# A change to a kernel

A Trainium2 kernel in Tile for eight cores. Each change is traced through the code before it is run; then its result is given, and at the end why.

## The inputs

From the reference program:

~~~python
D_MODEL = 1024
BATCH = 1
SEQ = 512
DEPTH = 1
HEAD_DIM = 64
BRANCH_WIDTH = D_MODEL // 2
N_BRANCHES = 4
Q_BLOCK = 128
FOX_HEADS = BRANCH_WIDTH // HEAD_DIM
LRU_BLOCKS = 8
LRU_BLOCK_DIM = BRANCH_WIDTH // LRU_BLOCKS
CONV_WIDTH = 4
LRU_C = 8.0
NSA_HEADS = BRANCH_WIDTH // HEAD_DIM
NSA_KV_HEADS = 2
NSA_GROUP = NSA_HEADS // NSA_KV_HEADS
NSA_KV_WIDTH = NSA_KV_HEADS * HEAD_DIM
CMP_BLOCK = 32
CMP_STRIDE = 16
CMP_HIDDEN = 2 * HEAD_DIM
SLC_BLOCK = 64
SLC_TOPK = 16
SLC_LOCAL = 2
SLC_FORCE_SCORE = 1e6
WINDOW = 512
SG_CHUNK = 128
SG_GROUPS = 8
SG_GROUP_DIM = BRANCH_WIDTH // SG_GROUPS
NORM_EPS = 1e-6
NEG_INF = -1e30
kernel_name = "hybrid_fox_rglru_nsa_sgmlp_block"
~~~

## The kernel

This version passes the check below.

~~~python
from concourse import mybir, bass
G = [list(range(8))]
ALL = ("core_a", "core_b", "hbm")
BF = mybir.dt.bfloat16
F32 = mybir.dt.float32
ACT = mybir.ActivationFunctionType
OP = mybir.AluOpType
AX = mybir.AxisListType
EPS = 1e-6
NEG = -1e30
C = dict(qa=0, ka=512, va=1024, fa=1536, ga=1544, xb=2056, gb=2568, qc=3080, kcc=3592, vcc=3720,
         ksc=3848, vsc=3976, kwc=4104, vwc=4232, gate=4360, gc=4384, ud=4896, vd=5408, gd=5920, mg=6432)
def input_shard_spec():
    return {
        "b_forget": (None, ALL),
        "conv_w": (None, None, ALL),
        "conv_b": (None, ALL),
        "w_rg_a": (None, ALL, None, None),
        "b_rg_a": (None, ALL),
        "w_rg_x": (None, ALL, None, None),
        "b_rg_x": (None, ALL),
        "lru_lambda": (None, ALL),
        "ln_v_g": (None, ALL),
        "w_spatial": (None, ALL, None, None),
        "b_spatial": (None, ALL, None),
        "w_branch": (None, None, None, ALL),
    }
def kernel(tc, ins, outs):
    nc = tc.nc
    out = outs[0]
    act = nc.scalar.activation
    V, P, PE = nc.vector, nc.gpsimd, nc.tensor
    LNEXP, EXPTANH, GELU = "natural_log_exp_and_others", "exp_and_others", "gelu_and_others"
    from contextlib import ExitStack
    with ExitStack() as es:
        ET = mybir.EngineType
        es.enter_context(tc.manual_schedule(engines={ET.Activation, ET.DVE, ET.Pool, ET.PE}))
        pool = es.enter_context(tc.sbuf_pool(name="sb", bufs=1))
        rot = es.enter_context(tc.sbuf_pool(name="rot", bufs=2))
        zp = es.enter_context(tc.psum_pool(name="zp", bufs=2))
        sp = es.enter_context(tc.psum_pool(name="sp", bufs=3))
        tp = es.enter_context(tc.psum_pool(name="tp", bufs=2))
        yp = es.enter_context(tc.psum_pool(name="yp", bufs=1))
        def T(shape, dt, name):
            return pool.tile(shape, dt, name=name)
        def Z(name="z"):
            return zp.tile([128, 512], F32, name="z")
        col = lambda ap: ap.rearrange("(p o) -> p o", o=1)
        aset = nc.scalar.preload_act_table_set
        xs = T([128, 4, 1024], BF, "xs")
        xv = ins["x"][0].rearrange("(t p) d -> p t d", p=128)
        aset(LNEXP)
        gR = T([8, 128], BF, "gR")
        nc.sync.dma_start(out=gR[:], in_=ins["norm_g"][0].rearrange("(k d) -> k d", d=128))
        for t in range(4):
            nc.sync.dma_start(out=xs[:, t, :], in_=xv[:, t, :])
        pid = nc.sync.partition_id()
        grp = pid // 4
        wv = ins["w_in"][0].rearrange("(k p) c -> p k c", p=128)
        def seg(tile, off, name, idx=None):
            base = C[name]
            src = wv[:, :, base:base + 512] if idx is None else wv[:, :, base:base + 128]
            i = pid if idx is None else idx
            nc.sync.dma_start(out=tile[:, :, off:off + 64], in_=src[:, :, bass.ds(i * 64, 64)])
        q4 = pid % 4
        wE = T([128, 8, 128], BF, "wE")
        nc.sync.dma_start(out=wE[:, :, 0:64], in_=wv[:, :, C["kcc"]:C["kwc"] + 128][:, :, bass.ds((q4 + (q4 * 3) // 8) * 128 + grp * 64, 64)])
        seg(wE, 64, "xb")
        wA = T([128, 8, 128], BF, "wA"); seg(wA, 0, "qa"); seg(wA, 64, "qc")
        wK = T([128, 8, 164], BF, "wK"); seg(wK, 0, "vd"); seg(wK, 68, "va")
        nc.sync.dma_start(out=wK[:, :, 132:164], in_=wv[:, :, C["vsc"]:C["vwc"] + 128][:, :, bass.ds((q4 // 2) * 256 + (q4 % 2) * 32 + grp * 64, 32)])
        wg24 = T([128, 8, 24], BF, "wg24")
        nc.sync.dma_start(out=wg24[:], in_=wv[:, :, C["gate"]:C["gate"] + 24])
        wf8 = T([128, 8, 8], BF, "wf8")
        nc.sync.dma_start(out=wf8[:], in_=wv[:, :, C["fa"]:C["fa"] + 8])
        wB = T([128, 8, 128], BF, "wB"); seg(wB, 0, "ka"); seg(wB, 64, "ud")
        w1 = T([128, 8, 128], BF, "w1")
        for h, w in enumerate(("cmp_k_w1", "cmp_v_w1")):
            nc.sync.dma_start(out=w1[64 * h:64 * h + 64], in_=ins[w][0].rearrange("(s d) h -> d s h", d=64)[:, bass.ds(q4 * 8, 8), :])
        posT = T([128, 8], BF, "posT")
        for h in range(2):
            nc.sync.dma_start(out=posT[64 * h:64 * h + 64, :], in_=ins["cmp_pos"][0].rearrange("s d -> d s")[:, bass.ds(q4 * 8, 8)])
        w2 = T([128, 128], BF, "w2")
        nc.sync.dma_start(out=w2[:, 0:64], in_=ins["cmp_k_w2"][0])
        nc.sync.dma_start(out=w2[:, 64:128], in_=ins["cmp_v_w2"][0])
        wsp = T([128, 128], BF, "wsp")
        nc.sync.dma_start(out=wsp[:], in_=ins["w_spatial"][0, 0])
        bsp = T([1, 128], BF, "bsp")
        nc.sync.dma_start(out=bsp[:], in_=ins["b_spatial"][0, 0:1, :])
        knr = T([32, 64], BF, "knr")
        nc.sync.dma_start(out=knr[:], in_=ins["kn_c"][0:1, :].broadcast_to([32, 64]))
        lng = T([128, 64], BF, "lng")
        nc.sync.dma_start(out=lng[:], in_=ins["ln_v_g"][0:1, :].broadcast_to([128, 64]))
        wD = T([128, 8, 128], BF, "wD")
        wC = T([128, 8, 128], BF, "wC")
        def load_dc():
            V.memset(wD[0:1, 0, 0:1], 0.0)
            seg(wD, 0, "gb")
            seg(wD, 64, "gd")
            seg(wC, 0, "ga")
            seg(wC, 64, "gc")
        wM = {}
        def load_m(n, gate=True):
            t = T([128, 8, 128], BF, f"wM{n}")
            if gate:
                V.memset(t[0:1, 0, 0:1], 0.0)
            b = C["mg"] + n * 1024
            nc.sync.dma_start(out=t[:], in_=wv[:, :, b:b + 1024][:, :, bass.ds(pid * 128, 128)])
            wM[n] = t
        wb = T([128, 4, 4, 128], BF, "wb")
        def load_wb():
            V.memset(wb[0:1, 0, 0, 0:1], 0.0)
            nc.sync.dma_start(out=wb[:].rearrange("p n j c -> p n (j c)"),
                              in_=ins["w_branch"][0].rearrange("n (p j) c -> p n (j c)", j=4))
        quarter = pid % 4
        wo = T([128, 8, 256], BF, "wo")
        xsl = T([128, 256], BF, "xsl")
        wo8 = T([128, 8, 128], BF, "wo8")
        xs8 = T([128, 2, 128], BF, "xs8")
        def load_wo():
            V.memset(wo[0:1, 0, 0:1], 0.0)
            wov = ins["w_out"][0].rearrange("(k p) c -> p k c", p=128)
            nc.sync.dma_start(out=wo[:], in_=wov[:, :, bass.ds(quarter * 256, 256)])
            nc.sync.dma_start(out=xsl[:], in_=ins["x"][0][256:512, :][bass.ds((pid // 4) * 128, 128), bass.ds(quarter * 256, 256)])
            nc.sync.dma_start(out=wo8[:], in_=wov[:, :, bass.ds(pid * 128, 128)])
            nc.sync.dma_start(out=xs8[:], in_=ins["x"][0][0:256, :].rearrange("(t p) c -> p t c", p=128)[:, :, bass.ds(pid * 128, 128)])
        pidv = nc.vector.partition_id()
        q4v = pidv % 4
        zer = T([128, 512], BF, "zer")
        V.memset(zer[:], 0.0)
        ident = T([128, 128], BF, "ident")
        P.memset(ident[:], 1.0)
        P.affine_select(out=ident[:], in_=ident[:], pattern=[[-1, 128]], compare_op=OP.is_equal, fill=0.0,
                        base=0, channel_multiplier=1)
        c_eps = T([128, 1], F32, "c_eps")
        V.memset(c_eps[:], EPS)
        c_one = T([128, 1], F32, "c_one")
        V.memset(c_one[:], 1.0)
        c_tiny = T([128, 1], F32, "c_tiny")
        V.memset(c_tiny[:], 1e-35)
        ones3 = T([2, 128], BF, "ones3")
        V.memset(ones3[:], -1.0)
        c_nh = T([128, 1], F32, "c_nh")
        V.memset(c_nh[:], -0.5)
        fsel = T([64, 4], F32, "fsel")
        V.memset(fsel[:], 0.0)
        V.memset(fsel[:, 2:4], 1.0)
        flag = T([64, 4], F32, "flag")
        kvall = T([64, 8, 512], BF, "kvall")
        vall = T([128, 8, 128], BF, "vall")
        bsta = T([128, 8, 24], F32, "bsta")
        hall = T([128, 8, 62], F32, "hall")
        ybdall = T([128, 2, 4, 512], BF, "ybdall")
        yacall = [T([128, 2, 4, 256], BF, f"yacall{h}") for h in range(2)]
        mTs = {1: T([128, 8, 128], BF, "mT1")}
        yall2 = [T([128, 4, 128], BF, f"yall2{q}") for q in range(2)]
        mT2 = [T([128, 8, 128], BF, f"mT2{q}") for q in range(2)]
        fall2 = [T([128, 8, 128], BF, f"fall2{q}") for q in range(2)]
        fall = {1: T([128, 8, 256], BF, "fall1")}
        cc = es.enter_context(tc.collective(replica_groups=G, sems=15,
                                            shared_outs=[t[:] for t in (kvall, vall, bsta, hall, ybdall, *yacall, mTs[1], fall[1], *yall2, *mT2, *fall2)]))
        sems = list(cc.sems)
        def send(dst, srcs, **kw):
            sem = sems.pop(0)
            for d, s_ in srcs:
                cc.remote_dma_broadcast_einops(d, s_, remote_sem=sem, **kw)
            cc.wait_inc(sem, 16 * len(srcs), acquire=[dst])
        bones = T([128, 128], BF, "bones")
        P.memset(bones[:], 0.0)
        P.memset(bones[0:64, 0:64], 1.0 / 64)
        P.memset(bones[64:128, 64:128], 1.0 / 64)
        ld = P.dma_start
        g4 = T([128, 3], BF, "g4")
        ld(out=g4[0:64, 1:2], in_=col(ins["kn_a"][0]))
        ld(out=g4[64:128, 1:2], in_=col(ins["kn_c"][0]))
        ld(out=g4[0:64, 2:3], in_=col(ins["kn_c"][0]))
        ld(out=g4[64:128, 2:3], in_=col(ins["kn_c"][0]))
        ld(out=g4[0:64, 0:1], in_=col(ins["qn_a"][0]))
        ld(out=g4[64:128, 0:1], in_=col(ins["qn_c"][0]))
        gain = T([128, 3], F32, "gain")
        warm = zp.tile([128, 512], F32, name="z")
        for i in range(4):
            PE.matmul(warm[:], lhsT=zer[:, 0:128], rhs=zer[:], start=True, stop=True)
        for i in range(3):
            PE.matmul(warm[:], lhsT=zer[:, 0:128], rhs=zer[:], start=True, stop=True)
        gp = sp.tile([128, 8], BF, name="s")
        PE.transpose(gp[:], gR[:], ident[0:8, 0:8])
        gT = T([128, 8], BF, "gT")
        V.tensor_copy(gT[:], gp[:])
        gTf = T([128, 8], F32, "gTf")
        V.tensor_copy(gTf[:], gp[:])
        xnT = T([128, 8, 512], BF, "xnT")
        ss = T([128, 4], F32, "ss")
        rs = T([128, 4], F32, "rs")
        xn = T([128, 4, 1024], BF, "xn")
        sq = T([128, 4, 1024], BF, "sq")
        zE, zA = warm, Z()
        def ss_act(t):
            act(sq[:, t, :], xs[:, t, :], ACT.Square, accum_out=ss[:, t:t + 1])
        def ss_dve(t):
            V.scalar_tensor_tensor(out=sq[:, t, :], in0=xs[:, t, :], scalar=1.0, in1=xs[:, t, :], op0=OP.mult, op1=OP.mult,
                                   accum_out=ss[:, t:t + 1])
        def rstd(a, b):
            act(rs[:, a:b], ss[:, a:b], ACT.Ln, scale=1.0 / 1024, bias=c_eps[:])
            act(rs[:, a:b], rs[:, a:b], ACT.Exp, scale=-0.5)
        def scale(t):
            V.tensor_scalar_mul(xn[:, t, :], xs[:, t, :], rs[:, t:t + 1])
        def warmup(n, m=128):
            for _ in range(n):
                PE.matmul(dummy[:, 0:m], lhsT=zer[:, 0:128], rhs=zer[:, 0:m], start=True, stop=True)
        xps = {}
        def trans(t, pl=None):
            xp = tp.tile([128, 8, 128], BF, name="pT") if pl is None else pl.tile([128, 8, 128], BF, name="s")
            for k in range(8):
                PE.transpose(xp[:, k, :], xn[:, t, k * 128:(k + 1) * 128], ident[:])
            xps[t] = xp
        def xcopy(t, ks=range(8)):
            a, b = ks[0], ks[-1] + 1
            V.tensor_tensor(out=xnT[:, a:b, t * 128:(t + 1) * 128], in0=xps[t][:, a:b, :],
                            in1=gT[:, a:b].unsqueeze(2).to_broadcast([128, b - a, 128]), op=OP.mult)
        def half_ab(t, ps, w):
            for k in range(8):
                PE.matmul(ps[:, 128 * t:128 * t + 128], lhsT=w[:, k, :], rhs=xnT[:, k, 128 * t:128 * t + 128],
                          start=(k == 0), stop=(k == 7), skip_group_check=True)
        def baf(t):
            half_ab(t, zE, wE)
            half_ab(t, zA, wA)
        dummy = sp.tile([128, 512], F32, name="s")
        def xcopy_act(t, ks):
            for k in ks:
                act(xnT[:, k, t * 128:(t + 1) * 128], xps[t][:, k, :], ACT.Copy, scale=gTf[:, k:k + 1])
        ss_act(0)
        rstd(0, 1)
        scale(0)
        ss_dve(2)
        ss_act(1)
        rstd(1, 2)
        warmup(8)
        trans(0)
        scale(1)
        xcopy(0)
        warmup(8)
        trans(1)
        ss_act(3)
        rstd(2, 4)
        xcopy_act(1, range(8))
        scale(2)
        scale(3)
        half_ab(0, zE, wE)
        trans(2, sp)
        trans(3, sp)
        half_ab(0, zA, wA)
        xcopy(2)
        xcopy(3)
        baf(1)
        kT = T([128, 512], BF, "kT")
        qT = T([128, 512], BF, "qT")
        q2T = T([64, 512], BF, "q2T")
        sqs, nrm = {}, {}
        def qk_sq(h):
            c = slice(256 * h, 256 * h + 256)
            s2 = rot.tile([128, 512], BF, name="s2", bufs=2)
            act(s2[:, 0:256], zA[:, c], ACT.Square)
            act(s2[:, 256:512], zE[:, c], ACT.Square)
            sqs[h] = s2
        def qk_ms(h):
            pm = sp.tile([128, 512], F32, name="s")
            PE.matmul(pm[:], lhsT=bones[:], rhs=sqs[h][:], start=True, stop=True)
            rr = rot.tile([128, 512], F32, name="rr")
            act(rr[:], pm[:], ACT.Ln, bias=c_eps[:])
            act(rr[:, 0:256], rr[:, 0:256], ACT.Exp, scale=-0.5)
            act(rr[0:64, 256:512], rr[0:64, 256:512], ACT.Exp, scale=flag[0:64, 1:2])
            nrm[h] = rr
        kvm = T([64, 512], BF, "kvm")
        def qk_out(h):
            c = slice(256 * h, 256 * h + 256)
            V.scalar_tensor_tensor(out=kvm[:, c], in0=zE[0:64, c], scalar=flag[0:64, 3:4], in1=nrm[h][0:64, 256:512], op0=OP.mult, op1=OP.mult)
            V.scalar_tensor_tensor(out=qT[:, c], in0=zA[:, c], scalar=gain[:, 0:1], in1=nrm[h][:, 0:256], op0=OP.mult, op1=OP.mult)
        def q2_out(h):
            c = slice(256 * h, 256 * h + 256)
            P.tensor_copy(q2T[:, c], qT[64:128, c])
        V.tensor_copy(flag[0:64, 0:1], fsel[:, bass.ds(q4v, 1)])
        V.tensor_scalar_mul(flag[0:64, 1:2], flag[0:64, 0:1], -0.5)
        V.tensor_scalar(flag[0:64, 2:3], g4[0:64, 2:3], -1.0, flag[0:64, 0:1], OP.add, OP.mult)
        V.tensor_scalar_add(flag[0:64, 3:4], flag[0:64, 2:3], 1.0)
        qk_sq(0)
        baf(2)
        qk_ms(0)
        V.tensor_scalar_mul(gain[:, 0:1], g4[:, 0:1], 0.125)
        V.tensor_copy(gain[:, 1:3], g4[:, 1:3])
        baf(3)
        maskn = T([128, 128], BF, "maskn")
        P.memset(maskn[:], 0.0)
        P.affine_select(out=maskn[:], in_=maskn[:], pattern=[[-1, 128]], compare_op=OP.is_ge, fill=NEG,
                        base=0, channel_multiplier=1)
        tri = T([128, 512], BF, "tri")
        P.memset(tri[:], 1.0)
        P.affine_select(out=tri[:], in_=tri[:], pattern=[[1, 512]], compare_op=OP.is_ge, fill=0.0,
                        base=0, channel_multiplier=-1)
        bfg = T([128, 1], BF, "bfg")
        ld(out=bfg[:], in_=ins["b_forget"][0:1, 0:1].broadcast_to([128, 1]))
        lam = T([128, 1], BF, "lam")
        cw = T([128, 5], BF, "cw")
        ld(out=cw[64:128, 0:4], in_=ins["conv_w"][0].rearrange("j c -> c j"))
        wrg = T([128, 128], BF, "wrg")
        for u in range(2):
            r = slice(64 * u, 64 * u + 64)
            ld(out=cw[r, 4:5], in_=col(ins["conv_b"][0]))
            ld(out=lam[r, :], in_=col(ins["lru_lambda"][0]))
            ld(out=wrg[r, 0:64], in_=ins["w_rg_a"][0, 0])
            ld(out=wrg[r, 64:128], in_=ins["w_rg_x"][0, 0])
        brg = T([128, 2], BF, "brg")
        bh = T([128, 2], F32, "bh")
        for u in range(2):
            r = slice(64 * u, 64 * u + 64)
            ld(out=brg[r, 0:1], in_=col(ins["b_rg_a"][0]))
            ld(out=brg[r, 1:2], in_=col(ins["b_rg_x"][0]))
        onesr = T([1, 64], BF, "onesr")
        V.memset(onesr[:], 1.0)
        rowm = T([2, 1], F32, "rowm")
        P.memset(rowm[:], 0.0)
        P.affine_select(out=rowm[:], in_=rowm[:], pattern=[[0, 1]], compare_op=OP.not_equal, fill=-1.0,
                        base=-1, channel_multiplier=1)
        F = {}
        X = {}
        def op(name, *args):
            def reg(f):
                F[name] = lambda: f(*args)
                return f
            return reg
        xbp = T([128, 515], BF, "xbp")
        V.memset(xbp[64:128, 0:3], 0.0)
        zgs = T([128, 33 * 16], BF, "zgs")
        V.memset(zgs[:, 512:528], 0.0)
        kcT = T([128, 32], BF, "kcT")
        V.memset(kcT[:], 0.0)
        lk = T([128, 5], F32, "lk")
        cwf = T([128, 5], F32, "cwf")
        bff = T([128, 1], F32, "bff")
        cd = T([128, 4, 64], BF, "cd")
        kf = T([128, 4, 68], F32, "kf")
        vdz, fg = kf[:, :, 0:64], kf[:, :, 64:67]
        vat = T([128, 4, 64], BF, "vat")
        vh = T([128, 4, 32], BF, "vh")
        gt = T([128, 4, 3], F32, "gt")
        gv = T([128, 4, 64], F32, "gv")
        gu = T([128, 512], BF, "gu")
        bst = T([128, 4, 6], F32, "bst")
        ksw = T([128, 512], BF, "ksw")
        vsw = T([128, 4, 128], BF, "vsw")
        tb = T([128, 8, 31], BF, "tb")
        gbase = (pidv // 4) * 4
        def YAC():
            if "yac" not in X:
                X["yac"] = yp.tile([128, 512], F32, name="y")
                PE.matmul(X["yac"][:], lhsT=zer[:, 0:128], rhs=zer[:], start=True, stop=True, skip_group_check=True)
            return X["yac"]
        cm01 = T([128, 4, 32], F32, "cm01")
        cmneg = T([128, 4, 32], F32, "cmneg")
        @op("cms")
        def _():
            P.memset(cm01[:], 1.0)
            P.affine_select(out=cm01[:], in_=cm01[:], pattern=[[128, 4], [-16, 32]], compare_op=OP.is_ge, fill=0.0,
                            base=-31, channel_multiplier=1)
            P.memset(cmneg[:], 0.0)
            P.affine_select(out=cmneg[:], in_=cmneg[:], pattern=[[128, 4], [-16, 32]], compare_op=OP.is_ge, fill=NEG,
                            base=-31, channel_multiplier=1)
        op("sq1", 1)(qk_sq)
        op("ms1", 1)(qk_ms)
        for h in range(2):
            op(f"qo{h}", h)(qk_out)
            op(f"q2{h}", h)(q2_out)
        @op("rr1")
        def _():
            pass
        @op("skv")
        def _():
            send(kvall[:], [(kvall[:], kvm[:])], repeat="R p f -> S p R f")
        @op("ksw")
        def _():
            for u in range(2):
                V.tensor_copy(ksw[64 * u:64 * u + 64, :], kvall[:, bass.ds(gbase + 2 + u, 1), :].rearrange("p o f -> p (o f)"))
        @op("zgs")
        def _():
            for u in range(2):
                V.tensor_copy(zgs[64 * u:64 * u + 64, 0:512], kvall[:, bass.ds(gbase + u, 1), :].rearrange("p o f -> p (o f)"))
        @op("tb")
        def _():
            V.tensor_tensor(out=tb[:], in0=zgs[:, bass.ds(q4v * 8, 496)].rearrange("p (j s) -> p s j", s=16)[:, 0:8, :],
                            in1=posT[:].unsqueeze(2).to_broadcast([128, 8, 31]), op=OP.add)
        def hid(a):
            X[f"h{a}"] = h = (tp.tile([128, 512], F32, name="pT") if a else sp.tile([128, 512], F32, name="s"))
            for s in range(8):
                PE.matmul(h[:, 0:31], lhsT=w1[a:a + 64, s, :], rhs=tb[a:a + 64, s, :], start=(s == 0), stop=(s == 7))
        op("hkv", 0)(hid)
        op("hv", 64)(hid)
        hpart = T([128, 2, 31], F32, "hpart")
        @op("hp")
        def _():
            for a in range(2):
                V.tensor_copy(hpart[:, a, :], X[f"h{64 * a}"][:, 0:31])
        @op("sh")
        def _():
            send(hall[:], [(hall[:], hpart[:].rearrange("p a j -> p (a j)"))], repeat="R p f -> S p R f")
        sqB = T([64, 512], BF, "sqB")
        rrB = T([64, 512], F32, "rrB")
        def zB(h):
            if h == 0:
                X["zB"] = yp.tile([128, 512], F32, name="y")
            for k in range(4 * h, 4 * h + 4):
                PE.matmul(X["zB"][:], lhsT=wB[:, k, :], rhs=xnT[:, k, :], start=(k == 0), stop=(k == 7))
        op("zB0", 0)(zB)
        op("zB1", 1)(zB)
        @op("sqB")
        def _():
            act(sqB[:], X["zB"][0:64, :], ACT.Square)
        @op("msB")
        def _():
            X["pB"] = sp.tile([128, 512], F32, name="s")
            PE.matmul(X["pB"][0:64, :], lhsT=bones[0:64, 0:64], rhs=sqB[:], start=True, stop=True)
        @op("rrB")
        def _():
            act(rrB[:], X["pB"][0:64, :], ACT.Ln, bias=c_eps[0:64, :])
            act(rrB[:], rrB[:], ACT.Exp, scale=-0.5)
        @op("ko")
        def _():
            V.scalar_tensor_tensor(out=kT[0:64, :], in0=X["zB"][0:64, :], scalar=gain[0:64, 1:2], in1=rrB[:], op0=OP.mult, op1=OP.mult)
        op("GELU", GELU)(aset)
        op("LN2", LNEXP)(aset)
        @op("gu")
        def _():
            act(gu[64:128, :], X["zB"][64:128, :], ACT.Gelu)
        @op("wkg")
        def _():
            V.tensor_copy(wK[:, :, 64:67], wg24[:].rearrange("p k (s h) -> p k s h", h=8)[:, :, :, bass.ds(pidv, 1)].rearrange("p k s o -> p k (s o)"))
            V.tensor_copy(wK[:, :, 67:68], wf8[:, :, bass.ds(pidv, 1)])
            V.tensor_copy(bff[:], bfg[:])
        def ktile(h):
            X[f"K{h}"] = ps = sp.tile([128, 512], F32, name="s")
            for t in (2 * h, 2 * h + 1):
                for k in range(8):
                    PE.matmul(ps[:, 164 * (t % 2):164 * (t % 2) + 164], lhsT=xnT[:, k, t * 128:(t + 1) * 128], rhs=wK[:, k, :],
                              start=(k == 0), stop=(k == 7), skip_group_check=True)
        def kcopy(h):
            pv_ = X[f"K{h}"][:, 0:328].rearrange("p (t c) -> p t c", t=2)
            V.tensor_copy(vh[:, 2 * h:2 * h + 2, :], pv_[:, :, 132:164])
            V.tensor_copy(kf[:, 2 * h:2 * h + 2, :], pv_[:, :, 0:68])
            V.tensor_copy(vat[:, 2 * h:2 * h + 2, :], pv_[:, :, 68:132])
        for h in range(2):
            op(f"K{h}", h)(ktile)
            op(f"ky{h}", h)(kcopy)
        @op("svh")
        def _():
            send(vall[:], [(vall[:], vh[:].rearrange("p t c -> p (t c)"))], repeat="R p f -> S p R f")
        @op("vsw")
        def _():
            V.tensor_copy(vsw[:].rearrange("p t (q c) -> p q t c", q=4),
                          vall[:, bass.ds(gbase, 4), :].rearrange("p q (t c) -> p q t c", c=32))
        fls = T([128, 3, 4], F32, "fls")
        fsp = T([128, 2, 4, 2], BF, "fsp")
        chi = T([2, 512], BF, "chi")
        caug = T([2, 512], BF, "caug")
        @op("fl0")
        def _():
            V.tensor_scalar(fls[:, 0, :], kf[:, :, 67], bff[:], 0.0, OP.add, OP.min)
        @op("flA")
        def _():
            act(fls[:, 1, :], kf[:, :, 67], ACT.Abs, bias=bff[:])
            act(fls[:, 1, :], fls[:, 1, :], ACT.Exp, scale=-1.0)
            act(fls[:, 1, :], fls[:, 1, :], ACT.Ln, bias=c_one[:])
        @op("fl1")
        def _():
            ls = fls[:, 2, :]
            lsb = ls.unsqueeze(2).to_broadcast([128, 4, 2])
            V.tensor_sub(ls, fls[:, 0, :], fls[:, 1, :])
            V.tensor_copy(fsp[:, 0], lsb)
            V.tensor_tensor(out=fsp[:, 1], in0=lsb, in1=fsp[:, 0], op=OP.subtract)
        @op("fcp")
        def _():
            X["fc"] = fc = sp.tile([128, 512], F32, name="s")
            for t in range(4):
                for h in range(2):
                    PE.matmul(fc[0:2, 128 * t:512], lhsT=fsp[:, h, t, :], rhs=tri[:, 0:512 - 128 * t], start=(t == 0 and h == 0), stop=True,
                              skip_group_check=True)
        @op("chi")
        def _():
            V.tensor_copy(chi[:], X["fc"][0:2, :])
        @op("caug")
        def _():
            V.scalar_tensor_tensor(out=caug[:], in0=chi[:], scalar=rowm[:], in1=X["fc"][0:2, :], op0=OP.mult, op1=OP.add)
        @op("gt")
        def _():
            act(gt[:], fg, ACT.Tanh, scale=0.5)
        @op("gts")
        def _():
            V.tensor_scalar(gt[:], gt[:], 1.0, 0.5, OP.add, OP.mult)
        @op("gv")
        def _():
            act(gv[:], vdz, ACT.Gelu)
        @op("bst")
        def _():
            for t in range(4):
                V.bn_stats(out=bst[:, t, :], in_=gv[:, t, :])
        @op("sbs")
        def _():
            send(bsta[:], [(bsta[:], bst[:].rearrange("p t s -> p (t s)"))], repeat="R p f -> S p R f")
        xc = T([128, 256], BF, "xc")
        rt = T([128, 512], F32, "rt")
        thr = rt[:, 0:256]
        tl = T([128, 256], F32, "tl")
        thi = T([128, 256], F32, "thi")
        a2 = T([128, 256], F32, "a2")
        la = T([128, 256], F32, "la")
        hc = T([128, 1], F32, "hc")
        hb = T([64, 512], F32, "hb")
        @op("lk1")
        def _():
            V.tensor_scalar_mul(lk[:, 0:1], lam[:], -1.0)
            V.tensor_tensor(out=lk[:, 1:2], in0=lk[:, 0:1], in1=lam[:], op=OP.min)
        @op("lkA")
        def _():
            act(lk[:, 1:2], lk[:, 1:2], ACT.Exp)
            act(lk[:, 1:2], lk[:, 1:2], ACT.Ln, bias=c_one[:])
        @op("lk2")
        def _():
            V.scalar_tensor_tensor(out=lk[:, 2:3], in0=lk[:, 0:1], scalar=0.0, in1=lk[:, 1:2], op0=OP.max, op1=OP.add)
            V.tensor_scalar_mul(lk[:, 3:4], lk[:, 2:3], -4.0)
            V.tensor_scalar_mul(lk[:, 4:5], lk[:, 2:3], -8.0)
        @op("cwp")
        def _():
            V.tensor_copy(cwf[64:128, :], cw[64:128, :])
            V.tensor_copy(cwf[0:64, 4:5], cw[0:64, 4:5])
            V.tensor_scalar_mul(bh[:], brg[:], 0.5)
        @op("cd")
        def _():
            for j in range(4):
                P.tensor_scalar_mul(cd[64:128, j, :], ident[64:128, 64:128], cwf[64:128, j:j + 1])
        @op("xbp")
        def _():
            V.tensor_copy(xbp[64:128, 3:515], zE[64:128, :])
        @op("cvp")
        def _():
            X["cv"] = cv = tp.tile([128, 512], F32, name="pT")
            for u in range(2):
                for j in range(4):
                    PE.matmul(cv[64 * u:64 * u + 64, 0:256], lhsT=cd[64:128, j, :], rhs=xbp[64:128, 256 * u + j:256 * u + j + 256],
                              start=(j == 0), stop=(j == 3), skip_group_check=True)
        @op("xc")
        def _():
            V.tensor_scalar_add(xc[:], X["cv"][:, 0:256], cwf[:, 4:5])
        @op("pr")
        def _():
            X["pr"] = pr = tp.tile([128, 512], F32, name="pT")
            for u in range(2):
                r = slice(64 * u, 64 * u + 64)
                for g in range(2):
                    c = slice(256 * g, 256 * g + 256)
                    PE.matmul(pr[r, c], lhsT=wrg[r, 64 * g:64 * g + 64], rhs=xc[r, :], start=True, stop=True, skip_group_check=True)
        @op("thr")
        def _():
            for g in range(2):
                c = slice(256 * g, 256 * g + 256)
                act(rt[:, c], X["pr"][:, c], ACT.Tanh, scale=0.5, bias=bh[:, g:g + 1])
        @op("tl")
        def _():
            act(tl[:], thr, ACT.Tanh, scale=lk[:, 3:4], bias=lk[:, 3:4])
        @op("thA")
        def _():
            V.scalar_tensor_tensor(out=thi[:], in0=rt[:, 256:512], scalar=1.0, in1=xc[:], op0=OP.add, op1=OP.mult)
        steps = [("s", 3), ("w", 3), ("s", 2), ("w", 2), ("a", 3), ("a", 2), ("s", 1), ("w", 1), ("s", 0), ("w", 0), ("a", 1), ("a", 0)]
        kswf = ksw[:]
        sk = dict(a=(kT[:], qT, 0, vat, 0, None), s=(kswf, q2T, 0, vsw, 0, 1), w=(kswf, qT, 64, vsw, 64, 2))
        S, ST, PB, PP, PT = {}, {}, {}, {}, {}
        def qk(x):
            kind, i = steps[x]
            kt, qt, r0, _, _, g = sk[kind]
            n = 128 * (i + 1)
            s = sp.tile([128, 512], F32, name="s")
            PE.matmul(s[:, n - 128:n], lhsT=ident[:], rhs=maskn[:], start=True, stop=False, skip_group_check=True)
            PE.matmul(s[:, 0:n], lhsT=qt[r0:r0 + 64, 128 * i:n], rhs=kt[r0:r0 + 64, 0:n], start=False, stop=True, skip_group_check=True)
            if g is None:
                PE.matmul(s[:, 0:n], lhsT=ones3[:], rhs=caug[:, 0:n], start=False, stop=True, skip_group_check=True)
            S[x] = s
        def mx(x):
            n = 128 * (steps[x][1] + 1)
            st = rot.tile([128, 4], F32, name="st", bufs=12)
            V.tensor_reduce(out=st[:, 0:1], in_=S[x][:, 0:n], axis=AX.X, op=OP.max, negate=True)
            ST[x] = st
        def ex(x):
            n = 128 * (steps[x][1] + 1)
            p = rot.tile([128, 512], BF, name="p", bufs=8)
            act(p[:, 0:n], S[x][:, 0:n], ACT.Exp, bias=ST[x][:, 0:1], accum_out=ST[x][:, 1:2])
            PB[x] = p
        def nm(x):
            kind, i = steps[x]
            g = sk[kind][5]
            n = 128 * (i + 1)
            p, st = PB[x], ST[x]
            V.reciprocal(st[:, 2:3], st[:, 1:2])
            if g is not None:
                V.tensor_scalar(p[:, 0:n], p[:, 0:n], st[:, 2:3], gt[:, i, g:g + 1], OP.mult, OP.mult)
            else:
                V.tensor_scalar_mul(p[:, 0:n], p[:, 0:n], st[:, 2:3])
        def tr(x):
            pp = tp.tile([128, 4, 128], BF, name="pT")
            for j in range(steps[x][1] + 1):
                PE.transpose(pp[:, j, :], PB[x][:, 128 * j:128 * j + 128], ident[:])
            PP[x] = pp
        def cp(x):
            n = steps[x][1] + 1
            pt = rot.tile([128, 4, 128], BF, name="pt", bufs=6)
            nc.scalar.copy(pt[:, 0:n, :], PP[x][:, 0:n, :])
            PT[x] = pt
        def pv(x):
            kind, i = steps[x]
            _, _, _, vt, v0, _ = sk[kind]
            ro = 0 if kind == "a" else 64
            for j in range(i + 1):
                PE.matmul(YAC()[ro:ro + 64, 128 * i:128 * i + 128], lhsT=vt[:, j, v0:v0 + 64], rhs=PT[x][:, j, :],
                          start=False, stop=True, skip_group_check=True)
        for x in range(12):
            for nm_, f in (("qk", qk), ("mx", mx), ("ex", ex), ("nm", nm), ("tr", tr), ("cp", cp), ("pv", pv)):
                op(f"{nm_}{x}", x)(f)
        op("lm2", 2)(load_m)
        op("lwb")(load_wb)
        op("lwo")(load_wo)
        op("ldc")(load_dc)
        op("lm1", 1)(load_m)
        op("lm3", 3)(load_m)
        op("lm0", 0)(load_m)
        op("EXPT", EXPTANH)(aset)
        tbd = T([128, 2, 512], BF, "tbd")
        tac = T([128, 2, 512], BF, "tac")
        gates = {1: tbd[:, 0, :], 3: tbd[:, 1, :], 0: tac[:, 0, :], 2: tac[:, 1, :]}
        zm = {}
        th = {c: T([128, 512], BF, "th" + c) for c in "DC"}
        sg = {c: T([128, 512], BF, "sg" + c) for c in "DC"}
        sC, sD = sg["C"], sg["D"]
        def half(key, w, h):
            if h == 0:
                zm[key] = Z()
            for k in range(4 * h, 4 * h + 4):
                PE.matmul(zm[key][:], lhsT=(wM[key] if w is None else w)[:, k, :], rhs=xnT[:, k, :], start=(k == 0), stop=(k == 7))
        def sa(c):
            act(th[c][:], zm[c][:], ACT.Tanh, scale=0.5)
        def sb(c):
            V.scalar_tensor_tensor(out=sg[c][:], in0=th[c][:], scalar=1.0, in1=zm[c][:], op0=OP.add, op1=OP.mult)
        def mt(n):
            act(gates[n], zm[n][:], ACT.Tanh, scale=0.5)
        for c, w in (("D", wD), ("C", wC)):
            op(f"z{c}0", c, w, 0)(half)
            op(f"z{c}1", c, w, 1)(half)
            op(f"s{c}a", c)(sa)
            op(f"s{c}b", c)(sb)
        for n in range(4):
            op(f"m{n}0", n, None, 0)(half)
            op(f"m{n}1", n, None, 1)(half)
            op(f"mt{n}", n)(mt)
        hx = T([128, 62], F32, "hx")
        he = T([128, 62], F32, "he")
        hs = T([128, 62], BF, "hs")
        kcz = T([32, 64], F32, "kcz")
        kss = T([32, 1], F32, "kss")
        vcs = T([32, 64], BF, "vcs")
        kc2 = T([32, 64], F32, "kc2")
        kcn = T([32, 64], BF, "kcn")
        scm = T([128, 4, 32], F32, "scm")
        cst = T([128, 2, 4], F32, "cst")
        pc = T([128, 4, 32], BF, "pc")
        pcT = T([32, 512], BF, "pcT")
        @op("hx")
        def _():
            V.tensor_reduce(out=hx[:], in_=hall[:, bass.ds((pidv // 4) * 4, 4), :].rearrange("p r f -> p f r"), axis=AX.X, op=OP.add)
        @op("he")
        def _():
            act(he[:], hx[:], ACT.Exp, scale=-1.0)
        @op("hs")
        def _():
            V.tensor_scalar_add(he[:], he[:], 1.0)
            V.reciprocal(he[:], he[:])
            V.tensor_mul(hs[:], hx[:], he[:])
        @op("kcv")
        def _():
            X["kcv"] = kcv = tp.tile([128, 512], F32, name="pT")
            for o in range(2):
                PE.matmul(kcv[0:31, 64 * o:64 * o + 64], lhsT=hs[:, 31 * o:31 * o + 31], rhs=w2[:, 64 * o:64 * o + 64], start=True, stop=True,
                          skip_group_check=True)
        @op("kc1")
        def _():
            kcv = X["kcv"]
            V.tensor_copy(kcz[0:31, :], kcv[0:31, 0:64])
            V.tensor_copy(vcs[0:31, :], kcv[0:31, 64:128])
            V.scalar_tensor_tensor(out=kc2[0:31, :], in0=kcz[0:31, :], scalar=1.0 / 64, in1=kcz[0:31, :], op0=OP.mult, op1=OP.mult,
                                   accum_out=kss[0:31, :])
            V.tensor_scalar_add(kss[0:31, :], kss[0:31, :], EPS)
        @op("kpow")
        def _():
            P.tensor_tensor(out=kss[0:31, :], in0=kss[0:31, :], in1=c_nh[0:31, :], op=OP.pow)
        @op("kcn")
        def _():
            V.scalar_tensor_tensor(out=kcn[0:31, :], in0=kcz[0:31, :], scalar=kss[0:31, :], in1=knr[0:31, :], op0=OP.mult, op1=OP.mult)
        @op("kcp")
        def _():
            X["kcp"] = kcp = tp.tile([128, 128], BF, name="pT")
            PE.transpose(kcp[0:64, 0:31], kcn[0:31, :], ident[0:31, 0:31])
        @op("kct")
        def _():
            V.tensor_copy(kcT[0:64, 0:31], X["kcp"][0:64, 0:31])
        @op("sc")
        def _():
            X["sc"] = sc = tp.tile([128, 512], F32, name="pT")
            for i in range(4):
                PE.matmul(sc[:, 32 * i:32 * i + 32], lhsT=q2T[:, 128 * i:128 * i + 128], rhs=kcT[0:64, :], start=True, stop=True,
                          skip_group_check=True)
        @op("scm")
        def _():
            V.tensor_tensor(out=scm[:], in0=X["sc"][:, 0:128].rearrange("p (i c) -> p i c", i=4), in1=cmneg[:], op=OP.add)
            V.tensor_reduce(out=cst[:, 0, :], in_=scm[:], axis=AX.X, op=OP.max)
            V.tensor_tensor(out=scm[:], in0=scm[:], in1=cst[:, 0, :].unsqueeze(2).to_broadcast([128, 4, 32]), op=OP.subtract)
        @op("sce")
        def _():
            act(scm[:], scm[:], ACT.Exp)
        @op("cst")
        def _():
            V.tensor_mul(scm[:], scm[:], cm01[:])
            V.tensor_reduce(out=cst[:, 1, :], in_=scm[:], axis=AX.X, op=OP.add)
            V.tensor_scalar_max(cst[:, 1, :], cst[:, 1, :], 1e-30)
            V.reciprocal(cst[:, 1, :], cst[:, 1, :])
            V.tensor_mul(cst[:, 1, :], cst[:, 1, :], gt[:, :, 0])
            V.tensor_tensor(out=pc[:], in0=scm[:], in1=cst[:, 1, :].unsqueeze(2).to_broadcast([128, 4, 32]), op=OP.mult)
        @op("pcp")
        def _():
            X["pcp"] = pcp = tp.tile([128, 1024], BF, name="pT")
            for i in range(4):
                PE.transpose(pcp[0:32, 128 * i:128 * i + 128], pc[:, i, :], ident[:])
        @op("pct")
        def _():
            V.tensor_copy(pcT[:], X["pcp"][0:32, 0:512])
        @op("pvc")
        def _():
            PE.matmul(YAC()[64:128, :], lhsT=vcs[0:31, :], rhs=pcT[0:31, :], start=False, stop=True, skip_group_check=True)
        yac = T([128, 512], BF, "yac")
        ybd = T([128, 512], BF, "ybd")
        @op("a2e")
        def _():
            act(a2[:], thr, ACT.Exp, scale=lk[:, 4:5], bias=lk[:, 4:5])
        @op("a2m")
        def _():
            V.scalar_tensor_tensor(out=a2[:], in0=a2[:], scalar=1.0, in1=tl[:], op0=OP.add, op1=OP.mult)
        @op("a2l")
        def _():
            act(a2[:], a2[:], ACT.Ln, scale=-1.0, bias=c_tiny[:])
        @op("a2x")
        def _():
            act(a2[:], a2[:], ACT.Exp, scale=0.5)
        @op("a2t")
        def _():
            P.tensor_mul(a2[:], a2[:], thi[:])
        @op("la")
        def _():
            act(la[:], thr, ACT.Exp, scale=lk[:, 3:4], bias=lk[:, 3:4])
        @op("hb")
        def _():
            V.tensor_tensor_scan(out=hb[:, 0:256], data0=la[0:64, :], data1=a2[0:64, :], initial=0.0, op0=OP.mult, op1=OP.add)
            V.tensor_copy(hc[64:128, :], hb[:, 255:256])
            V.tensor_tensor_scan(out=hb[:, 256:512], data0=la[64:128, :], data1=a2[64:128, :], initial=hc[64:128, 0:1], op0=OP.mult, op1=OP.add)
        @op("yb")
        def _():
            V.scalar_tensor_tensor(out=ybd[0:64, :], in0=hb[:], scalar=0.25, in1=sD[0:64, :], op0=OP.mult, op1=OP.mult)
        bst2 = T([128, 4, 48], F32, "bst2")
        mv = T([128, 4, 2], F32, "mv")
        ri = T([128, 4], F32, "ri")
        vn = T([128, 4, 64], BF, "vn")
        gd2 = T([128, 512], BF, "gd2")
        wT = T([128, 128], BF, "wT")
        @op("bst2")
        def _():
            P.tensor_copy(bst2[:].rearrange("p t (r s) -> p t r s", s=6), bsta[:].rearrange("p r (t s) -> p t r s", s=6))
        @op("mv")
        def _():
            for t in range(4):
                V.bn_aggr(out=mv[:, t, :], in_=bst2[:, t, :])
            V.tensor_scalar_add(ri[:], mv[:, :, 1], EPS)
        @op("rip")
        def _():
            P.tensor_tensor(out=ri[:], in0=ri[:], in1=c_nh[:, 0:1].to_broadcast([128, 4]), op=OP.pow)
        @op("gvs")
        def _():
            for t in range(4):
                P.tensor_scalar(gv[:, t, :], gv[:, t, :], mv[:, t, 0:1], ri[:, t:t + 1], OP.subtract, OP.mult)
        @op("vn")
        def _():
            P.tensor_tensor(out=vn[:], in0=gv[:], in1=lng[:].unsqueeze(1).to_broadcast([128, 4, 64]), op=OP.mult)
        @op("gd2")
        def _():
            P.tensor_mul(gd2[64:128, :], gu[64:128, :], sD[64:128, :])
        @op("wtp")
        def _():
            X["wtp"] = wtp = tp.tile([128, 128], BF, name="pT")
            PE.transpose(wtp[:], wsp[:], ident[:])
        @op("wtc")
        def _():
            V.tensor_tensor(out=wT[:], in0=X["wtp"][:], in1=tri[:, 0:128], op=OP.mult)
        @op("mixp")
        def _():
            X["mix"] = mix = Z()
            PE.matmul(mix[64:128, :], lhsT=onesr[:], rhs=bsp[:].unsqueeze(1).to_broadcast([1, 4, 128]), start=True, stop=True, skip_group_check=True)
            for t in range(4):
                PE.matmul(mix[64:128, 128 * t:128 * t + 128], lhsT=vn[:, t, :], rhs=wT[:], start=False, stop=True, skip_group_check=True)
        @op("yd")
        def _():
            V.scalar_tensor_tensor(out=ybd[64:128, :], in0=X["mix"][64:128, :], scalar=0.5, in1=gd2[64:128, :], op0=OP.mult, op1=OP.mult)
        REP = dict(repeat="R (a j) f -> S (R a) j f", sizes={"j": 4})
        bdsem = sems.pop(0)
        mbd, mfin = {}, {}
        @op("gb")
        def _():
            cc.remote_dma_broadcast_einops(ybdall[:, 0], ybd[0:64, :], remote_sem=bdsem, **REP)
        @op("gd")
        def _():
            cc.remote_dma_broadcast_einops(ybdall[:, 1], ybd[64:128, :], remote_sem=bdsem, **REP)
            cc.wait_inc(bdsem, 32, acquire=[ybdall[:]])
        def gate(r, c):
            V.scalar_tensor_tensor(out=yac[r, c], in0=X["yac"][r, c], scalar=0.5, in1=sC[r, c], op0=OP.mult, op1=OP.mult)
        op("g1", slice(0, 128), slice(256, 512))(gate)
        op("g0", slice(64, 128), slice(0, 256))(gate)
        op("ga1", slice(0, 64), slice(128, 256))(gate)
        op("ga0", slice(0, 64), slice(0, 128))(gate)
        @op("s1")
        def _():
            send(yacall[1][:], [(yacall[1][:, n], yac[64 * n:64 * n + 64, 256:512]) for n in range(2)], **REP)
        @op("s0")
        def _():
            send(yacall[0][:, 1], [(yacall[0][:, 1], yac[64:128, 0:256])], **REP)
        def sa_(q):
            send(yall2[q][:], [(yall2[q][:], yac[0:64, 128 * q:128 * q + 128])], **REP)
        def proj_bd(h):
            c = slice(256 * h, 256 * h + 256)
            X[f"bd{h}"] = ps = Z()
            for b, n in enumerate((1, 3)):
                for j in range(4):
                    PE.matmul(ps[:, 256 * b:256 * b + 256], lhsT=wb[:, n, j, :], rhs=ybdall[:, b, j, c], start=(j == 0), stop=(j == 3),
                              skip_group_check=True)
        def post_bd(h):
            c = slice(256 * h, 256 * h + 256)
            m = T([128, 2, 256], BF, f"mb{h}")
            V.scalar_tensor_tensor(out=m[:], in0=tbd[:, :, c], scalar=1.0, in1=X[f"bd{h}"][:].rearrange("p (b f) -> p b f", b=2), op0=OP.add, op1=OP.mult)
            o = T([128, 256], BF, f"mbd{h}")
            V.tensor_add(o[:], m[:, 0, :], m[:, 1, :])
            mbd[h] = o
        def proj(h, b):
            X[f"p{b}{h}"] = ps = Z()
            for j in range(4):
                PE.matmul(ps[:, 0:256], lhsT=wb[:, 2 * b, j, :], rhs=yacall[h][:, b, j, :], start=(j == 0), stop=(j == 3))
        def post(h, b):
            m = T([128, 256], BF, f"ma{h}{b}")
            V.scalar_tensor_tensor(out=m[:], in0=tac[:, b, 256 * h:256 * h + 256], scalar=1.0, in1=X[f"p{b}{h}"][:, 0:256], op0=OP.add, op1=OP.mult)
            if b == 1:
                o = T([128, 256], BF, f"mac{h}")
                V.tensor_add(o[:], m[:], mbd[h][:])
                mbd[h] = o
            else:
                o = T([128, 2, 4, 128], BF, f"mfin{h}")
                dup = lambda a: a[:].rearrange("p (b t) -> p b t", b=2).unsqueeze(2).to_broadcast([128, 2, 4, 128])
                V.tensor_tensor(out=o[:], in0=dup(m), in1=dup(mbd[h]), op=OP.add)
                mfin[h] = o
        for h in (0, 1):
            op(f"pbd{h}", h)(proj_bd)
            op(f"pbm{h}", h)(post_bd)
            op(f"pc{h}", h, 1)(proj)
            op(f"pcm{h}", h, 1)(post)
        op("pa1", 1, 0)(proj)
        op("pam1", 1, 0)(post)
        @op("a2a")
        def _():
            send(mTs[1][:], [(mTs[1][:], mfin[1][:].rearrange("p b q t -> p (b q) t"))], rearrange="R p S t -> S p R t")
        @op("fn1")
        def _():
            X["fn1"] = fp = Z()
            for k in range(8):
                PE.matmul(fp[:, 0:256], lhsT=mTs[1][:, k, :], rhs=wo[:, k, :], start=(k == 0), stop=(k == 7))
        fin1 = T([128, 256], BF, "fin1")
        @op("fnm1")
        def _():
            V.scalar_tensor_tensor(out=fin1[:], in0=X["fn1"][:, 0:256], scalar=0.5, in1=xsl[:], op0=OP.mult, op1=OP.add)
        @op("f1")
        def _():
            send(fall[1][:], [(fall[1][:], fin1[:])], repeat="R p f -> S p R f")
        @op("o1")
        def _():
            ov = out[0].rearrange("(h t p) c -> h p t c", p=128, t=2)
            fv = fall[1][:].rearrange("p (t q) c -> p t (q c)", q=4)
            nc.sync.dma_start(out=ov[1], in_=fv)
        mq = {q: T([128, 128], BF, f"mq{q}") for q in range(2)}
        finq = {q: T([128, 128], BF, f"finq{q}") for q in range(2)}
        def proj_q(q):
            X[f"pq{q}"] = ps = Z()
            for j in range(4):
                PE.matmul(ps[:, 0:128], lhsT=wb[:, 0, j, :], rhs=yall2[q][:, j, :], start=(j == 0), stop=(j == 3))
        def post_q(q):
            c = slice(128 * q, 128 * q + 128)
            V.scalar_tensor_tensor(out=mq[q][:], in0=tac[:, 0, c], scalar=1.0, in1=X[f"pq{q}"][:, 0:128], op0=OP.add, op1=OP.mult)
            V.tensor_add(mq[q][:], mq[q][:], mbd[0][:, c])
        def send_m(q):
            send(mT2[q][:], [(mT2[q][:], mq[q][:])], repeat="R p f -> S p R f")
        def final_q(q):
            X[f"fq{q}"] = fp = Z()
            for k in range(8):
                PE.matmul(fp[:, 0:128], lhsT=mT2[q][:, k, :], rhs=wo8[:, k, :], start=(k == 0), stop=(k == 7))
        def fin_q(q):
            V.scalar_tensor_tensor(out=finq[q][:], in0=X[f"fq{q}"][:, 0:128], scalar=0.5, in1=xs8[:, q, :], op0=OP.mult, op1=OP.add)
        def send_f(q):
            send(fall2[q][:], [(fall2[q][:], finq[q][:])], repeat="R p f -> S p R f")
        def out_q(q):
            ov = out[0][128 * q:128 * q + 128, :]
            fv = fall2[q][:].rearrange("p r c -> p (r c)")
            for t in range(2):
                (nc.sync if t else nc.scalar).dma_start(out=ov[64 * t:64 * t + 64, :], in_=fv[64 * t:64 * t + 64, :])
        for q in (0, 1):
            for nm_, f in (("sa", sa_), ("pq", proj_q), ("pqm", post_q), ("sm", send_m), ("fq", final_q), ("fqm", fin_q), ("sf", send_f), ("oq", out_q)):
                op(f"{nm_}{q}", q)(f)
        order = ("ldc wkg xbp zB0 sq1 qo0 cms ms1 zB1 rr1 cwp q20 lk1 K1 cd lkA qo1 sqB K0 lk2 "
                 "ky1 skv q21 lm0 lm1 lm3 lm2 lwb msB lwo ky0 cvp rrB svh fl0 zD0 xc flA zgs ksw "
                 "pr GELU tb wtp zD1 wtc ko thr hkv vsw qk0 fl1 qk1 gv thA hv tl zC0 bst gu "
                 "hp sbs gt mx0 sh LN2 fcp mx1 zC1 chi a2e gts la caug ex0 a2m hx ex1 qk4 bst2 "
                 "nm0 a2l qk5 mv he a2x tr0 hs rip EXPT qk3 nm1 kcv a2t mx4 cp0 gvs sDa tr1 kc1 "
                 "pv0 ex4 sDb cp1 qk2 mx5 m10 sCa nm4 gd2 ex5 mx3 tr4 nm5 ex3 qk7 kpow pv1 mx2 vn "
                 "cp4 tr5 qk11 kcn ex2 mx7 m11 nm3 cp5 nm2 ex7 pv5 mx11 mt1 kcp tr2 sCb qk8 ex11 qk6 "
                 "mx8 pv4 cp2 kct mx6 sc ex8 m30 nm7 ex6 scm tr7 pv2 nm6 sce tr3 cp7 m31 cst cp3 "
                 "pv3 mt3 mixp hb pcp m00 yd qk10 yb m20 mx10 gb gd pct ex10 nm8 pvc nm10 tr8 m01 "
                 "cp8 g1 nm11 s1 pv8 qk9 mt0 m21 mx9 ex9 nm9 tr11 tr6 mt2 pv7 pbd1 cp11 cp6 tr9 pv6 "
                 "pbm1 pc1 cp9 pv9 tr10 pv11 g0 pa1 cp10 pcm1 s0 pv10 ga0 pbd0 ga1 sa0 pam1 sa1 pbm0 pc0 "
                 "a2a pq1 pcm0 pq0 pqm1 pqm0 fn1 sm1 sm0 fnm1 f1 fq1 fq0 fqm1 sf1 fqm0 sf0 o1 oq1 oq0 ")
        for name in order.split():
            F[name]()
~~~

## The check

Each version is built for the chip and then run in the instruction-level simulator with its race detector on. The run must end, and the outputs must be finite and agree with the reference within bounds. A version can fail by a data race, a semaphore race, a deadlock, NaN or inf, wrong values, a read of memory that it has not written, or a refusal by the build. The simulator fills memory that was never written with NaN and refuses most reads of bytes that still belong to an earlier tile. Tile gives a tile its slot at its first write; tiles of one tag take their slots in the order in which the code first writes them, while other ready work may be reordered; a deadlock over slots is found when the kernel is built.

## Change 1, to the kernel above

~~~diff
--- before.py
+++ after.py
@@ -919,17 +919,28 @@
         for q in (0, 1):
             for nm_, f in (("sa", sa_), ("pq", proj_q), ("pqm", post_q), ("sm", send_m), ("fq", final_q), ("fqm", fin_q), ("sf", send_f), ("oq", out_q)):
                 op(f"{nm_}{q}", q)(f)
-        order = ("ldc wkg xbp zB0 sq1 qo0 cms ms1 zB1 rr1 cwp q20 lk1 K1 cd lkA qo1 sqB K0 lk2 "
-                 "ky1 skv q21 lm0 lm1 lm3 lm2 lwb msB lwo ky0 cvp rrB svh fl0 zD0 xc flA zgs ksw "
-                 "pr GELU tb wtp zD1 wtc ko thr hkv vsw qk0 fl1 qk1 gv thA hv tl zC0 bst gu "
-                 "hp sbs gt mx0 sh LN2 fcp mx1 zC1 chi a2e gts la caug ex0 a2m hx ex1 qk4 bst2 "
-                 "nm0 a2l qk5 mv he a2x tr0 hs rip EXPT qk3 nm1 kcv a2t mx4 cp0 gvs sDa tr1 kc1 "
-                 "pv0 ex4 sDb cp1 qk2 mx5 m10 sCa nm4 gd2 ex5 mx3 tr4 nm5 ex3 qk7 kpow pv1 mx2 vn "
-                 "cp4 tr5 qk11 kcn ex2 mx7 m11 nm3 cp5 nm2 ex7 pv5 mx11 mt1 kcp tr2 sCb qk8 ex11 qk6 "
-                 "mx8 pv4 cp2 kct mx6 sc ex8 m30 nm7 ex6 scm tr7 pv2 nm6 sce tr3 cp7 m31 cst cp3 "
-                 "pv3 mt3 mixp hb pcp m00 yd qk10 yb m20 mx10 gb gd pct ex10 nm8 pvc nm10 tr8 m01 "
-                 "cp8 g1 nm11 s1 pv8 qk9 mt0 m21 mx9 ex9 nm9 tr11 tr6 mt2 pv7 pbd1 cp11 cp6 tr9 pv6 "
-                 "pbm1 pc1 cp9 pv9 tr10 pv11 g0 pa1 cp10 pcm1 s0 pv10 ga0 pbd0 ga1 sa0 pam1 sa1 pbm0 pc0 "
-                 "a2a pq1 pcm0 pq0 pqm1 pqm0 fn1 sm1 sm0 fnm1 f1 fq1 fq0 fqm1 sf1 fqm0 sf0 o1 oq1 oq0 ")
+        order = ("ldc wkg xbp zB0 cms sq1 qo0 zB1 lk1 q20 ms1 cwp lkA K0 cd rr1 lk2 K1 ky0 sqB "
+                 "qo1 msB ky1 q21 wtp cvp rrB skv wtc svh lm3 fl0 lm1 zD0 xc flA ko GELU pr fl1 "
+                 "zD1 zgs vsw gt fcp thr tb gts hkv ksw gv hv chi qk3 tl zC0 hp gu caug sh "
+                 "LN2 mx3 zC1 lm0 bst lm2 thA sbs qk4 a2e hx ex3 lwb qk6 a2m yz mx4 a2l qk0 he "
+                 "mx6 w2 a2x ex4 nm3 a2t hs tr3 EXPT qk5 nm4 kcv w2 bst2 cp3 mx5 sDa tr4 mv pv3 "
+                 "ex6 sDb rip cp4 qk1 nm6 sCa m20 lwo gd2 mx0 ex5 sCb la pv4 m21 gvs ex0 kc1 nm0 "
+                 "tr6 qk8 mt2 qk2 hb cp6 tr0 m30 kpow cp0 vn mx8 pv6 yb ex8 m31 nm8 gb kcn mx2 "
+                 "tr8 kcp mixp mt3 kct mx1 ex2 pv0 yd m10 ex1 nm5 gd cp8 nm1 sc pv8 tr5 scm qk9 "
+                 "m11 cp5 mx9 sce nm2 ex9 pv5 mt1 tr1 cst tr2 cp1 pbd1 cp2 nm9 pcp pbm1 tr9 pv1 cp9 "
+                 "pv2 pv9 pct qk7 qk11 mx7 pvc mx11 qk10 ex7 g1 m00 ex11 nm7 s1 mx10 nm11 ex10 tr7 m01 "
+                 "cp7 fz nm10 pv7 tr11 mt0 tr10 g0 pc1 s0 cp11 cp10 pv11 pa1 pcm1 pv10 ga0 pbd0 ga1 sa0 "
+                 "pam1 sa1 pbm0 a2a pc0 pq0 pcm0 w1 pq1 pqm0 pqm1 fn1 sm0 sm1 w2 fnm1 f1 fq0 fq1 fqm0 "
+                 "sf0 fqm1 sf1 o1 oq0 oq1 ")
+        def fill(n):
+            for _ in range(n):
+                PE.matmul((X["late"][0:64, :] if "late" in X else YAC()[0:64, :]), lhsT=zer[:, 0:64], rhs=zer[:], start="late" in X, stop=True,
+                          skip_group_check=True)
+        @op("fz")
+        def _():
+            X["late"] = sp.tile([128, 512], F32, name="s")
+        op("yz")(YAC)
+        for n in range(1, 13):
+            op(f"w{n}", n)(fill)
         for name in order.split():
             F[name]()
~~~

### Trace

1. Diff inventory.
   - The `order` string is replaced: same op names, plus `yz`, `w1`, `w2` (three uses before the tail, one `w1` and one `w2` in it) and `fz`. It alters engine order on PE, ACT, DVE and Pool, hence slot rotation in tags `s` (3), `z` (2), `pT` (2), `y` (1), `p` (8), `pt` (6), `st` (12), and the pop order of `sems`.
   - `fill(n)` adds matmuls of zeros into `YAC()[0:64, :]`, or into `X["late"][0:64, :]` once that exists.
   - `fz` makes a fourth-pool-style `s` tile, `op("yz")(YAC)` opens the `y` accumulator early, and a loop registers `w1` to `w12`.

   Correction to the count above: the string holds `w2` after `mx6`, `w2` after `kcv`, then `w1` after `pcm0` and `w2` after `sm1`. That makes two before the tail and two in it.

2. Names. Does any new key overwrite an old op? Existing keys beginning with w are `wkg`, `wtp`, `wtc`. The Python tensors `w1` and `w2` are not touched, since `op` stores under `F[...]`. Each `reg` closes over its own `args`, so the loop variable does not leak into it. Going through the numbered families, `qk`, `mx`, `ex`, `nm`, `tr`, `cp` and `pv` each appear twelve times, once per x. `lwo`, `lwb`, `lm0` to `lm3`, `ldc`, `GELU`, `LN2` and `EXPT` are also present.

3. Fill into `yac`. Does it disturb the accumulator? `YAC()` first runs a `start=True` matmul over 128 rows and 512 columns with `zer`, which sets the written bits. Before `fz`, `start="late" in X` is False, so each fill adds 0·0 to rows 0–63. The Trainium skill's PSUM page says a matmul without the first flag adds where the bit is set. Both early fills come before `g1`, the first read of the bank. Values are unchanged.

4. `y` slot. The first holder is `zB`; its readers are `sqB`, `ko` and `gu`. In the new order `gu` stands before `caug sh LN2`, and `yz` comes later, after `a2m`. The slot is free by then, with no wait on a later instruction.

5. Late tile. Is it opened on a free slot and by a starting write? The `s` sequence after `ms0` is ms1, K0, K1, pB, fc, hkv, qk3, 4, 6, 0, 5, 1, 8, 2, 9, 7, 11, 10, late. `late` takes the slot of S7, whose last reader `ex7` precedes `g1`. Its first write is `w1` with `start=True`; nothing reads it. M is 64 and N is 512, one bank, legal for PE.

6. Remaining `s` rotation, each tile against the readers that free its slot:
   - pB needs ms1's ACT reads: earlier. fc needs `ky0`, hkv needs `ky1`, qk3 needs `rrB`: all earlier.
   - qk4 needs `hp`: earlier. qk6 needs fc's readers: `chi` and `caug` precede `qk6`.
   - qk0 needs `ex3`; qk5 needs `ex4`; qk1 needs `ex6`; qk8 needs `ex5`; qk2 needs `ex0`; qk9 needs `ex8`; qk7 needs `ex2`; qk11 needs `ex1`; qk10 needs `ex9`. Each reads earlier in the string.

   No cycle in this tag.

7. `pT` rotation (2): wtp, cv, pr, hv, tr3, kcv, tr4, tr6, tr0, tr8, kcp, sc, tr5, tr1, tr2, pcp, tr9, tr7, tr11, tr10.
   - pr needs `wtc`, hv needs `xc`, tr3 needs `thr`, kcv needs `hp`, tr4 needs `cp3`.
   - tr6 needs `cp4`, tr0 `kc1`: "ex0 kc1 nm0 tr6", so met. tr8 needs `cp6`, kcp `cp0`, sc `kct`, tr5 `cp8`.
   - tr1 needs `scm`, tr2 `cp5`, pcp `cp1`, tr9 `cp2`, tr7 `pct`, tr11 `cp9`, tr10 `cp7`.

   All stand earlier.

8. `z` rotation (2): zE, zA, D, C, m2, m3, mix, m1, bd1, m0, pc1, pa1, bd0, pc0, pq0, pq1, fn1, fq0, fq1. D needs `xbp` and `qo1`. m2 needs `sDb`, and `m20` follows `sCa`. m3 needs `sCb`, which precedes `m30`. mix needs `mt2`, m1 needs `mt3`, bd1 needs `yd`, m0 needs `mt1`, pc1 needs `pbm1`, pa1 needs `mt0`, bd0 needs `pcm1`, pc0 needs `pam1`, pq0 needs `pbm0`, pq1 needs `pcm0`, fn1 needs `pqm0`, fq0 needs `pqm1`, fq1 needs `fnm1`. Every one precedes.

9. SBUF rotation. `p` with 8: the order is 3, 4, 6, 5, 0, 8, 2, 1, then ex9 reuses 3's buffer after `tr3`, ex7 after `tr4`, ex11 after `tr6`, ex10 after `tr0`. `pt` with 6: cp1 follows `pv3`, cp2 `pv4`, cp9 `pv6`, cp7 `pv0`, cp11 `pv8`, cp10 `pv5`. `st` has 12 for 12.

10. Producers before readers. `fl0` follows both `ky0` and `ky1`. `nm3`, the first user of `gt`, follows `gts`. `a2m` follows `tl`; `a2t` follows `thA`; `hb` follows `la` and `a2t`; `gvs` follows `mv` and `rip`; `mixp` follows `vn` and `wtc`; `gd2` and `yb` follow `sDb`. `pvc` needs `kc1` and `pct`: earlier.

11. Gates. `g1` covers columns 256–511, so it needs x = 0 to 5 and `pvc`: pv3, pv4, pv0, pv5, pv1, pv2 and pvc all precede. `g0` needs pv6, 7, 8, 9 and `pvc`: all precede, pv7 last. `ga0` needs pv11, `ga1` needs pv10: both earlier.

12. Activation tables. `flA`, `lkA` and `rrB` precede `GELU`. `gt`, `thr`, `gv`, `tl` and `gu` lie between `GELU` and `LN2`. `a2e`, `ex3`, `a2l`, `he`, `a2x` and `ex4` fall before `EXPT`. `la`, later `ex` ops, `sce` and the tanh ops fall after it, and no Ln remains.

13. Sends. `bdsem` plus skv, svh, sh, sbs, s1, s0, sa0, sa1, a2a, sm0, sm1, f1, sf0, sf1 make 15, matching `sems=15`; pop order is alike on all cores. `gb` and `gd` are now apart, with `yd` between. Does `yd` overwrite bytes that the `gb` DMA still reads? `gb` reads `ybd[0:64]`, `yd` writes `ybd[64:128]`: disjoint partitions. The wait stays after both sends and is for 32, the whole sum of the two at 16 each, so a partial count cannot satisfy it.

14. Forecast. Nothing found leads to a failure. The riskiest new access is the filler into the live `yac` bank; it closes on `start="late" in X` being False after `yz` has set the bits, with `zer` as both operands, and on its place ahead of `g1`. The slot orders are acyclic. A pass is expected.

Verdict before the run: it passes the check (chance of passing: 88 in 100).

### Result

The version passed the check.

## Why change 1 passed

A near version read memory that it had not written, or went out of bounds:

~~~text
concourse.bass_interp.WorkerFailure: Worker process crashed during simulation: 1 (exit code 1), 2 (exit code 1), 3 (exit code 1), 4 (exit code 1), 5 (exit code 1), 6 (exit code 1), 7 (exit code 1), 8 (exit code 1)
Worker 1 raised RuntimeError: Attempt to read data for sbuf tensor fall1_200 (id: 51) accessed memory that's uninitialized
(The other workers' errors are in this exception's `raised`, and on stderr.)
~~~

From that version to this one:

~~~diff
--- before.py
+++ after.py
@@ -921,16 +921,16 @@
                 op(f"{nm_}{q}", q)(f)
         order = ("ldc wkg xbp zB0 cms sq1 qo0 zB1 lk1 q20 ms1 cwp lkA K0 cd rr1 lk2 K1 ky0 sqB "
-                 "qo1 msB ky1 q21 cvp rrB skv lm3 svh fl0 lm1 zC0 xc flA ko pr GELU fl1 zC1 zgs "
-                 "ksw wtp thr fcp tb wtc qk3 gv chi hkv tl hv vsw zD0 gt gu caug LN2 gts hp "
-                 "zD1 thA sh bst lm0 mx3 sbs qk5 a2e lm2 yz lwb ex3 a2m hx a2l qk0 bst2 mx5 he "
-                 "qk4 a2x nm3 ex5 a2t mx0 tr3 EXPT qk1 mv f3 nm5 rip cp3 hs tr5 sCa pv3 f1 cp5 "
-                 "gvs sCb sDa kcv pv5 ex0 kc1 m10 la nm0 qk2 sDb kpow tr0 m11 vn mx2 cp0 kcn gd2 "
-                 "ex2 lwo hb kcp m30 mt1 m31 nm2 yb tr2 kct gb mx1 mt3 pv0 sc cp2 m00 mx4 ex1 "
-                 "scm ex4 pv2 m01 nm1 sce nm4 tr1 cst mt0 tr4 qk6 cp1 qk8 qk9 cp4 pv1 mixp mx8 mx9 "
-                 "ex8 mx6 pcp ex9 nm8 pv4 ex6 yd tr8 m20 cp8 nm6 gd nm9 pv8 qk7 pct qk11 mx7 pvc "
-                 "mx11 tr6 ex7 tr9 g1 qk10 ex11 nm7 s1 m21 cp6 nm11 cp9 mx10 pv9 tr7 ex10 pbd1 mt2 fz "
-                 "nm10 cp7 pc1 pbm1 pv7 pv6 tr11 tr10 g0 pa1 cp11 pcm1 s0 cp10 pv11 pv10 pbd0 ga0 ga1 sa0 "
-                 "pam1 sa1 f1 pbm0 a2a pc0 pq1 pcm0 f1 pq0 pqm1 pqm0 fn1 sm1 sm0 f2 fnm1 f1 fq1 fq0 "
-                 "fqm1 sf1 fqm0 sf0 o1 oq1 oq0 ")
+                 "qo1 msB ky1 q21 wtp cvp rrB skv wtc svh lm3 fl0 lm1 zD0 xc flA ko GELU pr fl1 "
+                 "zD1 zgs vsw gt fcp thr tb gts hkv ksw gv hv chi qk3 tl zC0 hp gu caug sh "
+                 "LN2 mx3 zC1 lm0 bst lm2 thA sbs qk4 a2e hx ex3 lwb qk6 a2m yz mx4 a2l qk0 he "
+                 "mx6 w2 a2x ex4 nm3 a2t hs tr3 EXPT qk5 nm4 kcv w2 bst2 cp3 mx5 sDa tr4 mv pv3 "
+                 "ex6 sDb rip cp4 qk1 nm6 sCa m20 lwo gd2 mx0 ex5 sCb la pv4 m21 gvs ex0 kc1 nm0 "
+                 "tr6 qk8 mt2 qk2 hb cp6 tr0 m30 kpow cp0 vn mx8 pv6 yb ex8 m31 nm8 gb kcn mx2 "
+                 "tr8 kcp mixp mt3 kct mx1 ex2 pv0 yd m10 ex1 nm5 gd cp8 nm1 sc pv8 tr5 scm qk9 "
+                 "m11 cp5 mx9 sce nm2 ex9 pv5 mt1 tr1 cst tr2 cp1 pbd1 cp2 nm9 pcp pbm1 tr9 pv1 cp9 "
+                 "pv2 pv9 pct qk7 qk11 mx7 pvc mx11 qk10 ex7 g1 m00 ex11 nm7 s1 mx10 nm11 ex10 tr7 m01 "
+                 "cp7 fz nm10 pv7 tr11 mt0 tr10 g0 pc1 s0 cp11 cp10 pv11 pa1 pcm1 pv10 ga0 pbd0 ga1 sa0 "
+                 "pam1 sa1 pbm0 a2a pc0 pq0 pcm0 w1 pq1 pqm0 pqm1 fn1 sm0 sm1 w2 fnm1 f1 fq0 fq1 fqm0 "
+                 "sf0 fqm1 sf1 o1 oq0 oq1 ")
         def fill(n):
             for _ in range(n):
@@ -942,5 +942,5 @@
         op("yz")(YAC)
         for n in range(1, 13):
-            op(f"f{n}", n)(fill)
+            op(f"w{n}", n)(fill)
         for name in order.split():
             F[name]()
~~~

The place where the change could most easily break is the table `F`, because `op(name, …)` assigns `F[name]` and a repeated name silently replaces the earlier op.

The new loop runs last and writes `op(f"w{n}", n)(fill)`. The existing keys that begin with w are `wkg`, `wtp` and `wtc`, and the tiles `w1` and `w2` are Python variables, so nothing is replaced. `f1` therefore still means `send(fall[1][:], …)`, and it stands before `o1` in the string.

The near version registered `op(f"f{n}", n)(fill)`. This replaced the send under `f1` with one zero matmul, so every `f1` in its string, including the one after `fnm1`, was a filler. Nothing wrote `fall[1]`, and `o1` read it: the message names `fall1_200` as uninitialized. The rule is the table's overwriting, taken from the code; the failing read comes from the message.

The fillers themselves are harmless. Before `fz`, `start` is False and zeros are added to a bank that `yz` has opened, ahead of `g1`. After `fz` they write only `X["late"]`, which nothing reads. The simulator pass fits this; a chip run is not run.

The trace in hindsight. Step 2 decided it: it tested the new keys against the names in `F` and found no overlap; such an overlap is exactly the near version's fault. Steps 3 and 5 close the other new access, the fillers.

Recounted, the `s`, `pT`, `z`, `p` and `pt` rotations and the fifteen semaphores of steps 5 to 9 and 13 agree with the string. Step 1 first says "three uses before the tail"; the string has two, as the step itself then corrects. The pass settles for the simulator the doubts about slot cycles and about `gb` and `gd` being split around `yd`.

To carry over. When a change registers generated names in a table of ops that an order string calls, check each new key against every existing one, since a later registration replaces a send without any error until its buffer is read.
